# A change to a kernel

A Trainium2 kernel in Tile. Each change is traced through the code before it is run; then its result is given, and at the end why.

## The inputs

From the reference program:

~~~python
D_MODEL = 1024
BATCH = 1
SEQ = 256
DEPTH = 2
GRID_W = 64
CTX_LEN = 256
ROPE_THETA = 10000.0
NORM_EPS = 1e-6
SUBLN_EPS = 1e-5
LN_EPS = 1e-5
Q_BLOCK = 128
A_GROUPS = 8
A_WIDTH = D_MODEL // 2
A_GROUP_DIM = A_WIDTH // A_GROUPS
A_CHUNK = 128
B_HEADS = 4
B_HEAD_DIM = 64
B_V_DIM = 2 * B_HEAD_DIM
B_WIDTH = B_HEADS * B_V_DIM
B_QK = B_HEADS * 2 * B_HEAD_DIM
EVEN_IN = 3 * A_WIDTH + 2 * B_QK + 2 * B_WIDTH
EVEN_MIX = A_WIDTH + B_WIDTH
EVEN_SPLITS = (A_WIDTH, 2 * A_WIDTH, 3 * A_WIDTH, 3 * A_WIDTH + B_QK,
               3 * A_WIDTH + 2 * B_QK, 3 * A_WIDTH + 2 * B_QK + B_WIDTH)
C_HEADS = 8
C_NOPE = 128
C_ROPE = 64
C_V = 128
C_Q_RANK = 256
C_KV_RANK = 128
C_WIDTH = C_HEADS * C_V
ODD_IN = C_Q_RANK + C_KV_RANK + C_ROPE + C_WIDTH
ODD_SPLITS = (C_Q_RANK, C_Q_RANK + C_KV_RANK, C_Q_RANK + C_KV_RANK + C_ROPE)
N_EVEN = (DEPTH + 1) // 2
N_ODD = DEPTH // 2
F32 = jnp.float32
HEAD_DIM = 64
HEADS_A = 8
HEADS_B = 8
HEADS_C = 8
WIDTH = HEADS_A * HEAD_DIM
def setup_inputs(seed=0):
    out = dict(first_inputs(seed))
    for name, value in second_inputs(seed + 1).items():
        if name != "x":
            out[name + "_2"] = value
    return out
def setup_inputs(seed=0):
    import zlib
    import numpy as np
    out = dict(_drawn_inputs(seed))
    spreads = {}
    factors = {'norm_w': 8.0,
     'ada_b': 5.768,
     'a_bs': 8.0,
     'a_ln_w': 8.0,
     'a_ln_b': 8.0,
     'b_lq1': 8.0,
     'b_lk1': 4.053,
     'b_lq2': 189.136,
     'b_lk2': 8.0,
     'b_subln_w': 8.0,
     'c_q_norm_w': 8.0,
     'c_wq_b': 2.697,
     'c_kv_norm_w': 8.0,
     'final_w': 2.702,
     'norm_gain_2': 4.118,
     'forget_bias_2': 2.866}
    for name, (base, spread) in spreads.items():
        noise = np.random.default_rng([zlib.crc32(name.encode()), seed]).standard_normal(out[name].shape)
        drawn = base * np.exp(spread * noise) if base else spread * noise
        out[name] = __import__('jax').numpy.asarray(drawn.astype(out[name].dtype))
    for name, factor in factors.items():
        out[name] = (out[name] * factor).astype(out[name].dtype)
    return out
~~~

## The kernel

This version passes the check below. Parts that the changes do not touch are left out, as marked.

~~~python
import math
from collections import deque
from contextlib import ExitStack
import numpy as np
import concourse.bass as bass
import concourse.tile as tile
from concourse import mybir
from concourse._compat import with_exitstack
import concourse._compat as _compat
def _warn_once_fixed(msg, *args, **kwargs):
    kwargs.pop("level", None)
    pass
_compat.warn_once_per_call_stack = _warn_once_fixed
_compat.log.warn_once_per_call_stack = _warn_once_fixed
try:
    import concourse.bass as _b
    _b.log.warn_once_per_call_stack = _warn_once_fixed
except Exception:
    pass
FT = mybir.dt.float32
FR = mybir.dt.float32r
AF = mybir.ActivationFunctionType
OP = mybir.AluOpType
AX = mybir.AxisListType
D = 1024
S = 256
NT = S // 128
KD = D // 128
BIG = 1e30
LOW = -2e38
GONE = -3e38
TOPK = 64
def _units(w):
    k, n = w.shape
    return w.reshape(k // 256, 2, 128, n // 512, 512).transpose(3, 0, 2, 1, 4).reshape(n // 512, k // 256, 128, 1024)
def _unit1(w):
    k, n = w.shape
    return w.reshape(k // 256, 2, 128, n).transpose(0, 2, 1, 3).reshape(k // 256, 128, 2 * n)
def _fcol(v):
    return v.reshape(-1, 128).T
def _consts():
# ... lines 42 to 57 left out
    sin2 = np.concatenate([-np.sin(a2), np.sin(a2)], axis=1).astype(f32)
    def tok(t):
        return t.reshape(NT, 128, -1).transpose(1, 0, 2).reshape(128, -1)
    big = np.concatenate([np.eye(128, dtype=f32), cmask, ctri, up, tok(cosl), tok(sinl), tok(cos2), tok(sin2)], axis=1)
    sel = np.tile(np.eye(2, dtype=f32), (2, 1))
    return big, sel
def _layout(i):
# ... lines 65 to 74 left out
    o["ada1"] = np.concatenate([_units(i["ada_w"][0][:, 2 * D:]), _units(i["ada_w"][1])])
    o["ew_in"] = _units(i["even_w_in"][0])
    o["a_ws"] = i["a_ws"][0].transpose(2, 0, 1)
    o["rows"] = np.concatenate([i["a_ln_w"][0], i["a_ln_b"][0], i["b_subln_w"][0], i["b_lq1"][0], i["b_lk1"][0],
                                i["b_lq2"][0], i["b_lk2"][0], i["c_q_norm_w"][0], i["c_kv_norm_w"][0]])
    o["rows2"] = np.concatenate([i["final_w"], i["norm_gain_2"][0], i["norm_gain_2"][1], i["final_gain_2"]]).reshape(4, D)
    o["fb"] = i["forget_bias_2"]
    o["ew_out"] = _units(i["even_w_out"][0])
    ow = i["odd_w_in"][0]
    o["ow_in"] = _unit1(ow[:, :448])
    o["ow_z"] = _units(ow[:, 448:])
    wq = i["c_wq_b"][0].reshape(256, 8, 192)
    o["wq"] = _units(np.concatenate([wq[:, :, :128].reshape(256, 1024), wq[:, :, 128:].reshape(256, 512)], axis=1))
    wkv = i["c_wkv_b"][0].reshape(128, 8, 2, 128)
    o["wk"] = wkv[:, :, 0, :].transpose(2, 1, 0).reshape(128, 2, 512).transpose(1, 0, 2)
    o["wv"] = wkv[:, :, 1, :].reshape(128, 2, 512).transpose(1, 0, 2)
    o["ow_out"] = _units(i["odd_w_out"][0])
    w2 = i["w_in_2"]
    o["w2"] = np.stack([_units(np.concatenate([w2[l][:, :6656], w2[l][:, 6736:]], axis=1)) for l in range(2)])
    o["w2m"] = np.stack([_unit1(w2[l][:, 6656:6736]) for l in range(2)])
    o["wb"] = np.stack([np.stack([_units(i["w_branch_2"][l, n]) for n in range(3)]) for l in range(2)])
    o["wo2"] = np.stack([_units(i["w_out_2"][l]) for l in range(2)])
    o["const"], o["sel"] = _consts()
    return {k: np.ascontiguousarray(v) for k, v in o.items()}
@with_exitstack
def kernel_body(ctx: ExitStack, tc: tile.TileContext, A, out):
    nc = tc.nc
    v_, s_, g_, pe = nc.vector, nc.scalar, nc.gpsimd, nc.tensor
    def pool(name, bufs, space=None):
        kw = {"space": space} if space is not None else {}
        return ctx.enter_context(tc.tile_pool(name=name, bufs=bufs, **kw))
    cst = pool("cst", 1)
    wp = pool("wp", 4)
    e8 = pool("e8", 8)
    xp = pool("xp", 1)
    wk = pool("wk", 1)
    sm = pool("sm", 4)
    dr = pool("dr", 2, bass.MemoryType.DRAM)
    pm = pool("pm", 3, bass.MemoryType.PSUM)
    pS = pool("ps", 2, bass.MemoryType.PSUM)
    pT = pool("pt", 2, bass.MemoryType.PSUM)
    pO = pool("po", 1, bass.MemoryType.PSUM)
    NHL = 12
    nbuf = {"t1": 6, "t2": 7, "t4": 4, "t8": 8, "a4": 2}
    def T(tag, shape, name="t", dt=FT):
        return (e8 if tag == "t8" else wk).tile(shape, dt, tag=tag, bufs=nbuf[tag], name=name)
    def bc(ap, shape):
        return ap.to_broadcast(shape)
    def tt(eng, o, a, b, op):
        eng.tensor_tensor(o, a, b, op=op)
    def split(src, shape, hi, lo):
        s_.copy(hi, src)
        tt(v_, lo, src, hi.bitcast(FT), OP.subtract)
    def load_unit(ap, n=1024, lo_eng=None, parts=2):
        raw = wp.tile([128, 1024], FT, tag="raw", bufs=4)
        nc.sync.dma_start(raw[:, :n], ap)
        out = []
        m = n // parts
        for c in range(parts):
            hi = wp.tile([128, 512], FR, tag="hi", bufs=NHL, name="hi")
            lo = wp.tile([128, 512], FR, tag="lo", bufs=NHL, name="lo")
            src = raw[:, c * m:(c + 1) * m]
            s_.copy(hi[:, :m], src)
            tt(lo_eng or v_, lo[:, :m], src, hi[:, :m].bitcast(FT), OP.subtract)
            out.append((hi, lo))
        return out
    main, bg, bg2 = [], deque(), []
    rate = [1]
    AHEAD = 4
    def stage(loads, fn, r=None):
        main.append((loads, fn, r))
    def pump(n=None):
        if bg2:
            next(bg2[0], None)
        for _ in range(rate[0] if n is None else n):
            while bg:
                try:
                    next(bg[0])
                    break
                except StopIteration:
                    bg.popleft()
    deferred = []
    def later(fn):
        deferred.append(fn)
    def flush():
        while deferred:
            deferred.pop(0)()
    def drain():
        flush()
        while bg:
            pump(1)
    def run_main(pre=()):
        pre = list(pre)
        for i, (loads, fn, r) in enumerate(main):
            units = pre + [ld() for ld in loads[len(pre):]]
            pre = [ld() for ld in main[i + 1][0][:AHEAD]] if i + 1 < len(main) else []
            if r is not None:
                rate[0] = r
            fn(units)
    def loads(ap, n=1024):
        return [(lambda u=u: load_unit(ap[u], n)) for u in range(ap.shape[0])]
    def mm3(o, lh, ll, rh, rl, first, last):
        pe.matmul(o, lh, rh, start=first, stop=False)
        pe.matmul(o, lh, rl, start=False, stop=False)
        pe.matmul(o, ll, rh, start=False, stop=last)
    def pcopy(o, a, i):
        if i % 2:
            v_.tensor_copy(o, a)
        else:
            s_.copy(o, a)
    def proj_tok(units, n, xts, evac, c0=0, n1=None):
        n1 = n if n1 is None else n1
        for xh, xl, t0, t in xts:
            ps = pm.tile([128, 512], FT, tag="mm")
            o = ps[:, :n1 - c0]
            nk = 2 * len(units)
            for k in range(nk):
                hi, lo = units[k // 2][k % 2]
                mm3(o, xh[:, k, t0:t0 + 128], xl[:, k, t0:t0 + 128], hi[:, c0:n1], lo[:, c0:n1],
                    k == 0, k == nk - 1)
            flush()
            evac(t, o)
            pump()
    def proj_feat(units, xh, xl, evac, c=0):
        nk = 2 * len(units)
        for cb in range(4):
            ps = pm.tile([128, 512], FT, tag="mm")
            o = ps[:, :S]
            for k in range(nk):
                hi, lo = units[k // 2][k % 2]
                b = cb * 128
                mm3(o, hi[:, b:b + 128], lo[:, b:b + 128], xh[:, k, :], xl[:, k, :], k == 0, k == nk - 1)
            flush()
            evac(c * 4 + cb, o)
            pump()
    cs = cst.tile([128, 384 + 128 + 256 + 256 + 64], FT, name="cs")
    ident = cst.tile([128, 128], FT, name="ident")
    sel = cst.tile([4, 2], FT, name="sel")
    cols = cst.tile([128, 16 + 48 + 8], FT, name="cols")
    cc = cst.tile([128, 8, 2], FT, name="cc")
    nrm = cst.tile([128, 384], FT, name="nrm")
    lrow = T("t2", [128, 384], "lrow")
    ln = T("t4", [128, 1024], "ln")
    s_.dma_start(cc, A["cc"])
    s_.dma_start(ident, A["const"][:, 0:128])
    s_.dma_start(sel, A["sel"])
    s_.dma_start(cols, A["cols"])
    start_units = {}
    def ld0(j):
        start_units["a", j] = [load_unit(A["ada0"][j, u], lo_eng=(g_, v_)[u]) for u in range(2)]
    def ldw(u):
        start_units["w", u] = load_unit(A["ew_in"][1, u])
    h = {nm: T("t8", [128, NT, D], "h_" + nm) for nm in ("x", "ctx")}
    nc.sync.dma_start(h["x"][:, 0, :], A["x"][0])
    ld0(0)
    for nm, t in (("x", 1), ("ctx", 0), ("ctx", 1)):
        nc.sync.dma_start(h[nm][:, t, :], A[nm][t])
    cmask = cs[:, 0:384]
    ctri = cs[:, 384:512]
    up = cs[:, 512:768]
    ones = cst.tile([128, 128], FR, name="ones")
# ... lines 236 to 241 left out
    mhalf = cst.tile([128, 8], FT, name="mhalf")
    v_.memset(mhalf, -0.5)
    def rsqrt_mean(ssq, n, width, eps):
        ms = sm.tile([128, 8], FT, tag="ms")
        v_.tensor_scalar(ms[:, :n], ssq, 1.0 / width, eps, op0=OP.mult, op1=OP.add)
        r = sm.tile([128, 8], FT, tag="rs")
        tt(g_, r[:, :n], ms[:, :n], mhalf[:, :n], OP.pow)
        return r
    def junk():
        return wk.tile([128, 512], mybir.dt.bfloat16, tag="junk", bufs=1, name="junk")
    def sumsq(src, n):
        ssq = sm.tile([128, 1], FT, tag="ssq")
        s_.activation(junk()[:, :n], src, AF.Square, accum_out=ssq)
        return ssq
    ssqs = {}
    def half_ssq(key, c, src):
        if c == 0:
            ssqs[key] = sm.tile([128, 2], FT, tag="ssqh", bufs=6, name="ssqh")
        s_.activation(junk()[:, :512], src, AF.Square, accum_out=ssqs[key][:, c:c + 1])
    def rsqrt_halves(q, eps):
        ms = sm.tile([128, 1], FT, tag="msh", name="msh")
        v_.tensor_scalar(ms, q[:, 0:1], q[:, 1:2], 1.0 / D, op0=OP.add, op1=OP.mult)
        v_.tensor_scalar(ms, ms, eps, None, op0=OP.add)
        r = sm.tile([128, 1], FT, tag="rsh", name="rsh")
        tt(g_, r, ms, mhalf[:, 0:1], OP.pow)
        return r
    ccs = cst.tile([128, 8, 2], FT, name="ccs")
# ... lines 269 to 271 left out
    c4 = cst.tile([128, 8, 4], FR, name="c4")
    v_.tensor_copy(c4[:, :, 0:2], ccs)
    tt(v_, c4[:, :, 2:4], ccs, c4[:, :, 0:2].bitcast(FT), OP.subtract)
    mod = [cst.tile([128, 8, 2, 2], FT, name=f"mod{l}") for l in range(2)]
    gate = [None, None]
    def mod_write(l, k, p2):
        m = mod[l][:, k]
        for i in range(2):
            b = 16 + 24 * l + 8 * i + k
            v_.tensor_scalar(m[:, i, :], p2[:, i, :], cols[:, b:b + 1], None, op0=OP.add)
        v_.tensor_scalar(m[:, 1, :], m[:, 1, :], 1.0, cols[:, l * 8 + k:l * 8 + k + 1], op0=OP.add, op1=OP.mult)
    def ada_block(j):
        units = start_units.pop(("a", j))
        ps = pT.tile([128, 512], FT, tag="pt", name="ps_ada")
# ... lines 286 to 292 left out
        p2 = pO.tile([128, 2, 2], FT, tag="o")
# ... lines 294 to 296 left out
    gcol = [cst.tile([128, 8, 2 - l], FT, name=f"gcol{l}") for l in range(2)]
    DVE_C = ()
    def ada_sums():
        due = None
        for l, c in ((0, 4), (0, 5), (1, 0), (1, 2), (1, 1), (1, 3), (1, 4), (1, 5)):
            nq = 1 if (l == 1 and c > 3) else 2
            acc = T("a4", [128, 2, 512], "acc")
            for u in range(4):
                w = wp.tile([128, 1024], FT, tag="raw", bufs=4, name="adaw")
                nc.sync.dma_start(w, A["ada1"][c + (2 if l else -4), u])
                for k in range(2):
                    if c in DVE_C and u + k > 0:
                        for q in range(nq):
                            v_.scalar_tensor_tensor(acc[:, q, :], w[:, k * 512:(k + 1) * 512],
                                                    ccs[:, 2 * u + k, q:q + 1], acc[:, q, :], op0=OP.mult, op1=OP.add)
                        continue
                    p = acc if u + k == 0 else T("t4", [128, 2, 512], "adap")
                    for q in range(nq):
                        s_.mul(p[:, q, :], w[:, k * 512:(k + 1) * 512], ccs[:, 2 * u + k, q:q + 1])
                    if p is not acc:
                        tt(g_, acc[:, :nq, :], acc[:, :nq, :], p[:, :nq, :], OP.add)
                if u == 3 and due is not None:
                    ada_end(*due)
                    due = None
                yield
            due = (l, c, nq, acc)
        yield
        ada_end(*due)
    def ada_end(l, c, nq, acc):
        red = sm.tile([128, 4, 2], FT, tag="red", bufs=1)
        for q in range(nq):
            pt = pT.tile([128, 4, 128], FT, tag="pt")
# ... lines 329 to 332 left out
        for j in range(4):
            b = 16 + 24 * l + 8 * i + k0 + j
            dst = mod[l][:, k0 + j, i, :] if c < 4 else gcol[l][:, k0 + j, :]
            v_.tensor_scalar(dst, red[:, j, :nq], cols[:, b:b + 1], None, op0=OP.add)
            if i == 1:
                v_.tensor_scalar(dst, dst, 1.0, cols[:, l * 8 + k0 + j:l * 8 + k0 + j + 1], op0=OP.add, op1=OP.mult)
    def make_gate(l):
        gate[l] = T("t8", [128, 2 - l, D], f"gate{l}")
        for q in range(2 - l):
            for c in range(2):
                dg = T("t2", [128, 4, 128], "dg")
                tt(v_, dg, bc(ident[:, None, :], [128, 4, 128]),
                   bc(gcol[l][:, c * 4:(c + 1) * 4, q:q + 1], [128, 4, 128]), OP.mult)
                dh, dl = (T("t2", [128, 512], "dgs", FR) for _ in range(2))
                df = dg.rearrange("p a b -> p (a b)")
                s_.copy(dh, df)
                tt(v_, dl, df, dh.bitcast(FT), OP.subtract)
                p2 = pm.tile([128, 512], FT, tag="mm")
                pe.matmul(p2, ones, dh, start=True, stop=False)
                pe.matmul(p2, ones, dl, start=False, stop=True)
                pcopy(gate[l][:, q, c * 512:(c + 1) * 512], p2, c)
    def norm_rows(src):
        for c in range(2):
            half_ssq("in", c, src[:, c * 512:(c + 1) * 512])
        r = rsqrt_halves(ssqs.pop("in"), 1e-6)
        xs = T("t4", [128, D], "xs")
        v_.tensor_scalar(xs, src, r, None, op0=OP.mult)
        return xs
    def modulate(src, k, l, q, X, sl):
        n = sl.stop - sl.start
        a, b = mod[l][:, k, 1, q:q + 1], mod[l][:, k, 0, q:q + 1]
        f = T("t1", [128, 256], "f")
        v_.tensor_scalar(f[:, :n], src, a, b, op0=OP.mult, op1=OP.add)
        s_.copy(X[0][:, k, sl], f[:, :n])
        tt(v_, X[1][:, k, sl], f[:, :n], X[0][:, k, sl].bitcast(FT), OP.subtract)
    def x_pair(nm, main=True):
        if main:
            return [xp.tile([128, KD, S], FR, tag=f"x{i}", name=f"x{i}_{nm}") for i in range(2)]
        return [T("t8", [128, KD, S], f"x{i}_{nm}", FR) for i in range(2)]
    def transpose_rows(xs, c):
        ps = pT.tile([128, 4, 128], FT, tag="pt")
        for j in range(4):
            pe.transpose(ps[:, j, :], xs[:, c * 512 + j * 128:c * 512 + (j + 1) * 128], ident)
        return ps
    raw_t = {nm: T("t8", [128, KD, S], "raw_" + nm) for nm in ("x", "ctx")}
    ld0(1)
    ldw(0)
    for nm in ("x", "ctx"):
        for t in range(NT):
            xs = norm_rows(h[nm][:, t, :])
            for c in range(2):
                ps = transpose_rows(xs, c)
                pcopy(raw_t[nm][:, c * 4:(c + 1) * 4, t * 128:(t + 1) * 128], ps, c)
    XL, XC = x_pair("l"), x_pair("c", False)
    xt4 = [(XL[0], XL[1], 0, 0), (XL[0], XL[1], 128, 1), (XC[0], XC[1], 0, 2), (XC[0], XC[1], 128, 3)]
    vn = T("t8", [128, 4, 512], "vn")
    ug = T("t8", [128, 4, 512], "ug")
    def ev_v(t, ps):
        s1 = sm.tile([128, 1], FT, tag="s1")
        s_.activation(vn[:, t, :], ps, AF.Gelu, accum_out=s1)
        mu = sm.tile([128, 1], FT, tag="mu")
        v_.tensor_scalar(mu, s1, 1.0 / 512, None, op0=OP.mult)
        v_.tensor_scalar(vn[:, t, :], vn[:, t, :], mu, None, op0=OP.subtract)
        ssq = sumsq(vn[:, t, :], 512)
        r = rsqrt_mean(ssq, 1, 512, 1e-5)
        v_.scalar_tensor_tensor(vn[:, t, :], vn[:, t, :], r[:, 0:1], ln_w, op0=OP.mult, op1=OP.mult)
        tt(v_, vn[:, t, :], vn[:, t, :], ln_b, OP.add)
    ps4 = [pm.tile([128, 512], FT, tag="mm", name=f"ps{t}") for t in range(3)]
    ps4.append(pS.tile([128, 512], FT, tag="s", name="ps3"))
    for j in range(KD):
        if j + 2 < KD:
            ld0(j + 2)
        if j % 2 == 1 and j < KD - 1:
            ldw((j + 1) // 2)
        ada_block(j)
        for q, (nm, X) in enumerate((("x", XL), ("ctx", XC))):
            modulate(raw_t[nm][:, j, :], j, 0, q, X, slice(0, S))
        hi, lo = start_units["w", j // 2][j % 2]
        for xh, xl, t0, t in xt4:
            mm3(ps4[t], xh[:, j, t0:t0 + 128], xl[:, j, t0:t0 + 128], hi, lo, j == 0, j == KD - 1)
    nc.sync.dma_start(ln, A["rows"][0:1024].partition_broadcast(128))
    nc.sync.dma_start(lrow, A["rows"][1024:1408].partition_broadcast(128))
    nc.sync.dma_start(nrm, A["rows"][1408:1792].partition_broadcast(128))
    nc.sync.dma_start(cs, A["const"][:, 128:])
    v_.tensor_copy(ones, cs[:, 640:768])
    def first(units):
        for t in range(4):
            ev_v(t, ps4[t])
    stage([], first)
    def ev_u(t, ps):
        s_.activation(ug[:, t, :], ps, AF.Gelu)
    def tok(n, xts, evac, **kw):
        return lambda units: proj_tok(units, n, xts, evac, **kw)
    stage(loads(A["ew_in"][0]), tok(512, xt4, ev_u))
    lam = cst.tile([128, 4], FT, name="lam")
    sub4 = cst.tile([128, 128], FT, name="sub4")
    lam_init = 0.8 - 0.6 * math.exp(-0.3 * 0)
    def make_lam(units):
        lj = T("t1", [128, 2, 64], "lj")
        for m in range(2):
            b = 128 + 128 * m
            tt(v_, lj[:, m, :], lrow[:, b:b + 64], lrow[:, b + 64:b + 128], OP.mult)
        v_.tensor_reduce(lam[:, 0:2], lj, axis=AX.X, op=OP.add)
        s_.activation(lam[:, 0:2], lam[:, 0:2], AF.Exp)
        tt(v_, lam[:, 2:3], lam[:, 0:1], lam[:, 1:2], OP.subtract)
        v_.tensor_scalar(lam[:, 2:3], lam[:, 2:3], lam_init, None, op0=OP.add)
        v_.tensor_scalar(sub4, subln, 0.5 * (1.0 - lam_init), None, op0=OP.mult)
        bg2.append(ada_sums())
    stage([], make_lam)
    def rope64(dst, src, t, nh):
        n = nh * 64
        tmp = T("t2", [128, 512], "ropet")
        tt(v_, dst.rearrange("p (h d) -> p h d", d=64), src.rearrange("p (h d) -> p h d", d=64),
           bc(cosl[:, t, None, :], [128, nh, 64]), OP.mult)
        s5 = src.rearrange("p (h g a j) -> p h g a j", g=2, a=2, j=16)
        t5 = tmp[:, :n].rearrange("p (h g a j) -> p h g a j", g=2, a=2, j=16)
        sn = sinl[:, t, :].rearrange("p (g a j) -> p g a j", g=2, a=2)
        for a in range(2):
            tt(v_, t5[:, :, :, a, :], s5[:, :, :, 1 - a, :], bc(sn[:, None, :, a, :], [128, nh, 2, 16]), OP.mult)
        tt(v_, dst, dst, tmp[:, :n], OP.add)
    L0 = {}
    def ev_qk(nm, sc):
        def f(t, ps):
            if t == 0:
                L0[nm] = T("t8", [128, 4, 512], nm) if sc else [T("t8", [128, 4, 512], nm, FR) for _ in range(2)]
            dst = L0[nm]
            q = T("t2", [128, 512], "qtok")
            if t < NT:
                rope64(q, ps, t, 8)
            else:
                s_.copy(q, ps)
            def post():
                p4 = transpose_rows(q, 0)
                sl = slice(t * 128, (t + 1) * 128)
                if sc is None:
                    s_.copy(dst[0][:, :, sl], p4)
                    tt(v_, dst[1][:, :, sl], p4, dst[0][:, :, sl].bitcast(FT), OP.subtract)
                else:
                    s_.mul(dst[:, :, sl], p4, sc)
            later(post)
        return f
    def ev_bv(t, ps):
        if t == 0:
            L0["V"] = T("t8", [128, 4, 512], "V")
        pcopy(L0["V"][:, t, :], ps, t)
    def after(fn, *pieces):
        def f(units):
            fn(units)
            for g, c in pieces:
                g(c)
        return f
    stage(loads(A["ew_in"][4]), tok(512, xt4, ev_qk("KT", None)))
    stage(loads(A["ew_in"][5]), tok(512, xt4, ev_bv))
    def mixing():
        ws = T("t4", [128, 8, 128], "ws")
        nc.sync.dma_start(ws, A["a_ws"])
        for g2 in range(4):
            ps = pO.tile([128, 2, 4, 64], FT, tag="o")
            for j in range(2):
                g = g2 * 2 + j
                pe.matmul(ps[:, j], ws[:, g, :], vn[:, :, g * 64:(g + 1) * 64], start=True, stop=True)
                u = ug[:, :, g * 64:(g + 1) * 64]
                v_.scalar_tensor_tensor(u, ps[:, j], cols[:, 64 + g:65 + g], u, op0=OP.add, op1=OP.mult)
            yield
    stage([], lambda units: bg.appendleft(mixing()))
    stage(loads(A["ew_in"][3]), tok(512, xt4, ev_qk("QT", -(64 ** -0.5))))
    def ev_bz(t, ps):
        if t == 0:
            L0["cat_b"] = T("t8", [128, 4, 512], "cat_b")
        z = L0["cat_b"][:, t, :]
        s_.activation(z, ps, AF.Tanh, scale=0.5)
        v_.scalar_tensor_tensor(z, z, 1.0, ps, op0=OP.add, op1=OP.mult)
    def diff_head(t, hd, o_ps, qs):
        KT, V = L0["KT"], L0["V"]
        lat = t < NT
        nk = 512 if lat else 256
        e = T("t4", [128, 2, 512], "e")
        rs = sm.tile([128, 2], FT, tag="rsum")
        for m in range(2):
            r = slice(64 * m, 64 * m + 64)
            s = pS.tile([128, 512], FT, tag="s")
            ks = slice(0, 512) if lat else slice(256, 512)
            mm3(s[:, :nk], qs[0][r, hd, :], qs[1][r, hd, :], KT[0][r, hd, ks], KT[1][r, hd, ks], True, True)
            mn = sm.tile([128, 1], FT, tag="mn")
            v_.tensor_reduce(mn, s[:, :nk], axis=AX.X, op=OP.min)
            s_.activation(e[:, m, :nk], s[:, :nk], AF.Exp, bias=mn, scale=-1.0, accum_out=rs[:, m:m + 1])
        yield
        rr = sm.tile([128, 2], FT, tag="rr")
        v_.reciprocal(rr, rs)
        v_.tensor_scalar(e[:, 0, :nk], e[:, 0, :nk], rr[:, 0:1], None, op0=OP.mult)
        v_.tensor_scalar(e[:, 1, :nk], e[:, 1, :nk], rr[:, 1:2], lam[:, 2:3], op0=OP.mult, op1=OP.mult)
        a = T("t2", [128, 512], "a")
        tt(v_, a[:, :nk], e[:, 0, :nk], e[:, 1, :nk], OP.subtract)
        n = nk // 128
        pt = pT.tile([128, 4, 128], FT, tag="pt")
        for j in range(n):
            pe.transpose(pt[:, j, :], a[:, j * 128:(j + 1) * 128], ident)
        at = T("t2", [128, 4, 128], "at")
        pcopy(at[:, :n], pt[:, :n], hd)
        yield
        for j in range(n):
            kt = j if lat else 2 + j
            pe.matmul(o_ps[:, hd, :], at[:, j, :], V[:, kt, hd * 128:(hd + 1) * 128], start=j == 0, stop=j == n - 1)
    def skew(gens):
        live = []
        gens = iter(gens)
        while True:
            g = next(gens, None)
            if g is not None:
                live.append(g)
            if not live:
                return
            for g in list(live):
                try:
                    next(g)
                except StopIteration:
                    live.remove(g)
            yield
    def diff_all():
        o_ps, qs = {}, {}
        def one(t, hd):
            if hd == 0:
                qs[t] = [T("t2", [128, 4, 128], "qs", FR) for _ in range(2)]
                qt = L0["QT"][:, :, t * 128:(t + 1) * 128]
                s_.copy(qs[t][0], qt)
                tt(v_, qs[t][1], qt, qs[t][0].bitcast(FT), OP.subtract)
                o_ps[t] = pO.tile([128, 4, 128], FT, tag="o", name="o_ps")
            yield from diff_head(t, hd, o_ps[t], qs[t])
            if hd < 3:
                return
            o = o_ps[t]
            ssq = sm.tile([128, 4], FT, tag="ssq4")
            for i in range(4):
                s_.activation(junk()[:, :128], o[:, i, :], AF.Square, accum_out=ssq[:, i:i + 1])
            r = rsqrt_mean(ssq, 4, 128, 1e-5)
            ob = T("t2", [128, 4, 128], "ob")
            for i in range(4):
                v_.scalar_tensor_tensor(ob[:, i, :], o[:, i, :], r[:, i:i + 1], sub4, op0=OP.mult, op1=OP.mult)
            z = L0["cat_b"][:, t, :]
            tt(v_, z, z, ob.rearrange("p h d -> p (h d)"), OP.mult)
        yield from skew(one(t, hd) for t in range(4) for hd in range(4))
    def ev_az(t, ps):
        z = T("t2", [128, 512], "qtok")
        s_.activation(z, ps, AF.Tanh, scale=0.5)
        v_.scalar_tensor_tensor(z, z, 1.0, ps, op0=OP.add, op1=OP.mult)
        v_.scalar_tensor_tensor(ug[:, t, :], z, 0.5, ug[:, t, :], op0=OP.mult, op1=OP.mult)
    stage(loads(A["ew_in"][6]), tok(512, xt4, ev_bz), 2)
    def go_attn(units):
        drain()
        bg.append(diff_all())
    main.insert(len(main) - 1, ([], go_attn, 2))
    stage(loads(A["ew_in"][2]), tok(512, xt4, ev_az), 2)
    def mk_gate(units):
        drain()
        make_gate(0)
    stage([], mk_gate)
    ct4 = []
    def concat(units):
        drain()
        for nm in ("x", "ctx"):
            h[nm] = T("t8", [128, NT, D], "h2_" + nm)
            nc.sync.dma_start(h[nm], A[nm].rearrange("t p d -> p t d"))
        CL, CX = x_pair("catl"), x_pair("catc", False)
        for c, src in ((0, ug), (1, L0["cat_b"])):
            for t in range(4):
                X = CL if t < NT else CX
                p4 = transpose_rows(src[:, t, :], 0)
                sl = slice((t % NT) * 128, (t % NT) * 128 + 128)
                hi, lo = X[0][:, c * 4:c * 4 + 4, sl], X[1][:, c * 4:c * 4 + 4, sl]
                s_.copy(hi, p4)
                tt(v_, lo, p4, hi.bitcast(FT), OP.subtract)
        ct4.extend([(CL[0], CL[1], 0, 0), (CL[0], CL[1], 128, 1), (CX[0], CX[1], 0, 2), (CX[0], CX[1], 128, 3)])
    stage([], concat)
    def gated_res(l, c, then=None):
        def f(t, ps):
            nm, q = ("x", 0) if t < NT else ("ctx", 1)
            d = h[nm][:, t % NT, c * 512:(c + 1) * 512]
            tmp = T("t2", [128, 512], "res")
            tt(v_, tmp, ps, gate[l][:, q, c * 512:(c + 1) * 512], OP.mult)
            tt(v_, d, d, tmp, OP.add)
            if l == 0 or t < NT:
                half_ssq((nm, t % NT), c, d)
            if l == 1:
                if c == 0 and t == 0:
                    B2["fin"] = row_gain(0)
                    B2["h"] = T("t8", [128, NT, D], "hx")
                hw = B2["h"][:, t, c * 512:(c + 1) * 512]
                tt(v_, hw, d, B2["fin"][:, c * 512:(c + 1) * 512], OP.mult)
                half_ssq(("w", t), c, hw)
            if then is not None:
                then(t)
        return f
    X1, B2 = {}, {}
    def row_gain(i):
        gt = T("t4", [128, D], "gain")
        g_.dma_start(gt, A["rows2"][i].partition_broadcast(128))
        return gt
    def norm1(t):
        nm, q = ("x", 0) if t < NT else ("ctx", 1)
        if t % NT == 0:
            X1[nm] = x_pair("1" + nm, q == 0)
        X = X1[nm]
        r = rsqrt_halves(ssqs.pop((nm, t % NT)), 1e-6)
        xs = T("t4", [128, D], "xs")
        sl = slice((t % NT) * 128, (t % NT + 1) * 128)
        for c in range(2):
            cl = slice(c * 512, (c + 1) * 512)
            v_.tensor_scalar(xs[:, cl], h[nm][:, t % NT, cl], r, None, op0=OP.mult)
        def post():
            for c in range(2):
                ps = transpose_rows(xs, c)
                f = T("t2", [128, 4, 128], "f4")
                for j in range(4):
                    k = c * 4 + j
                    s_.activation(f[:, j, :], ps[:, j, :], AF.Identity, bias=mod[1][:, k, 0, q:q + 1],
                                  scale=mod[1][:, k, 1, q:q + 1])
                hi, lo = X[0][:, c * 4:c * 4 + 4, sl], X[1][:, c * 4:c * 4 + 4, sl]
                v_.tensor_copy(hi, f)
                tt(v_, lo, f, hi.bitcast(FT), OP.subtract)
        later(post)
    stage(loads(A["ew_out"][0]), tok(512, ct4, gated_res(0, 0)))
    stage(loads(A["ew_out"][1]), tok(512, ct4, gated_res(0, 1, norm1)))
    O1 = {}
    def ev_in(t, ps):
        if t == 0:
            ckq = T("t8", [128, 4, 512], "ckq", FR)
            O1["cq"] = [ckq[:, i, :].rearrange("p (k t) -> p k t", k=2) for i in range(2)]
            O1["ck"] = [ckq[:, 2 + i, :].rearrange("p (k t) -> p k t", k=4) for i in range(2)]
            ckv = T("t8", [128, 4, 512], "ckv", FR)
            O1["kr"] = [ckv[:, i, :].rearrange("p (k t) -> p k t", k=4) for i in range(2)]
            O1["cv"] = [ckv[:, 2 + i, :].rearrange("p (k t) -> p k t", k=4) for i in range(2)]
        cqT, ckT, krT, cv = O1["cq"], O1["ck"], O1["kr"], O1["cv"]
        o = 256 if t < NT else 0
        kt = t + 2 if t < NT else t - 2
        n = T("t2", [128, 448], "cqn")
        ssq = sm.tile([128, 2], FT, tag="ssq2")
        s_.activation(junk()[:, :128], ps[:, o:o + 128], AF.Square, accum_out=ssq[:, 1:2])
        if t < NT:
            s_.activation(junk()[:, :256], ps[:, 0:256], AF.Square, accum_out=ssq[:, 0:1])
            r = rsqrt_mean(ssq[:, 0:1], 1, 256, 1e-6)
            v_.scalar_tensor_tensor(n[:, 0:256], ps[:, 0:256], r[:, 0:1], qnw, op0=OP.mult, op1=OP.mult)
        r = rsqrt_mean(ssq[:, 1:2], 1, 128, 1e-6)
        v_.scalar_tensor_tensor(n[:, 256:384], ps[:, o:o + 128], r[:, 0:1], kvnw, op0=OP.mult, op1=OP.mult)
        s_.copy(cv[0][:, kt, :], n[:, 256:384])
        tt(v_, cv[1][:, kt, :], n[:, 256:384], cv[0][:, kt, :].bitcast(FT), OP.subtract)
        kr = T("t1", [128, 128], "kr")
        if t < NT:
            rope64(kr[:, 0:64], ps[:, 384:448], t, 1)
        else:
            v_.tensor_copy(kr[:, 0:64], ps[:, 128:192])
        v_.tensor_copy(kr[:, 64:128], kr[:, 0:64])
        def post():
            pt = pT.tile([128, 4, 128], FT, tag="pt")
            if t < NT:
                for i in range(2):
                    pe.transpose(pt[:, i, :], n[:, i * 128:(i + 1) * 128], ident)
            pe.transpose(pt[:, 2, :], n[:, 256:384], ident)
            pe.transpose(pt[:, 3, :], kr, ident)
            if t < NT:
                sl = slice(t * 128, (t + 1) * 128)
                s_.copy(cqT[0][:, :, sl], pt[:, 0:2, :])
                tt(v_, cqT[1][:, :, sl], pt[:, 0:2, :], cqT[0][:, :, sl].bitcast(FT), OP.subtract)
            s_.copy(ckT[0][:, kt, :], pt[:, 2, :])
            tt(v_, ckT[1][:, kt, :], pt[:, 2, :], ckT[0][:, kt, :].bitcast(FT), OP.subtract)
            s_.copy(krT[0][:, kt, :], pt[:, 3, :])
            tt(v_, krT[1][:, kt, :], pt[:, 3, :], krT[0][:, kt, :].bitcast(FT), OP.subtract)
        later(post)
    def odd_in(units):
        XL, XC = X1["x"], X1["ctx"]
        proj_tok(units, 448, [(XL[0], XL[1], 0, 0), (XL[0], XL[1], 128, 1)], ev_in)
        proj_tok(units, 448, [(XC[0], XC[1], 0, 2), (XC[0], XC[1], 128, 3)], ev_in, c0=256)
    def ev_silu_t(dst):
        def f(cb, ps):
            s_.activation(dst[:, cb, :], ps, AF.Tanh, scale=0.5)
            v_.scalar_tensor_tensor(dst[:, cb, :], dst[:, cb, :], 1.0, ps, op0=OP.add, op1=OP.mult)
        return f
    def odd_z(c):
        def f(units):
            if c == 0:
                O1["z"] = T("t8", [128, 8, S], "zT")
            proj_feat(units, X1["x"][0], X1["x"][1], ev_silu_t(O1["z"]), c)
        return f
    def ev_qr(t, ps):
# ... lines 716 to 723 left out
        def post():
            qs = q2.rearrange("p h a d -> p (h a d)").bitcast(FT)
            for c in range(2):
                pcopy(O1["qr"][:, c * 4:c * 4 + 4, t * 128:(t + 1) * 128], transpose_rows(qs, c), c)
        later(post)
    def odd_qr(units):
        c = O1["cq"]
        proj_tok(units, 512, [(c[0], c[1], 0, 0), (c[0], c[1], 128, 1)], ev_qr)
    def hl(tag, src, name):
        t = T(tag, [128, 2, S], name, FR)
        s_.copy(t[:, 0, :], src)
        tt(v_, t[:, 1, :], src, t[:, 0, :].bitcast(FT), OP.subtract)
        return t
    def odd_qn(c):
        def f(units):
            if c == 0:
                O1["qp"] = [T("t8", [128, 8, S], f"qp{i}", FR) for i in range(2)]
            wk_hi, wk_lo = units[1][0]
            def ev(cb, ps):
                qn = hl("t2", ps, "qn")
                def post():
                    b = slice(cb % 4 * 128, cb % 4 * 128 + 128)
                    p = pm.tile([128, 512], FT, tag="mm", name="qp")
                    mm3(p[:, :S], wk_hi[:, b], wk_lo[:, b], qn[:, 0, :], qn[:, 1, :], True, True)
                    qh, ql = (x[:, cb, :] for x in O1["qp"])
                    s_.mul(qh, p[:, :S], -sc1)
                    v_.scalar_tensor_tensor(ql, p[:, :S], -sc1, qh.bitcast(FT), op0=OP.mult, op1=OP.subtract)
                later(post)
            proj_feat(units[:1], O1["cq"][0], O1["cq"][1], ev, c)
            if c == 1:
                flush()
        return f
    sc1 = (128 + 64) ** -0.5
    def mla_head(hd):
# ... lines 758 to 761 left out
        for t in range(NT):
            sl = slice(t * 128, (t + 1) * 128)
            s = (pS if t == 0 else pm).tile([128, 512], FT, tag="s" if t == 0 else "mm", name="s")
# ... lines 765 to 767 left out
            mx = sm.tile([128, 1], FT, tag="mn")
            v_.tensor_reduce(mx, s, axis=AX.X, op=OP.min)
            e = T("t2", [128, 512], "a")
            rs = sm.tile([128, 2], FT, tag="rsum")
            s_.activation(e, s, AF.Exp, bias=mx, scale=-1.0, accum_out=rs[:, 0:1])
            rr = sm.tile([128, 2], FT, tag="rr")
            v_.reciprocal(rr[:, 0:1], rs[:, 0:1])
            s_.mul(e, e, rr[:, 0:1])
            es.append(e)
        yield
        ph, pl = (T("t4", [128, 4, S], "pt_sb", FR) for _ in range(2))
# ... lines 779 to 784 left out
        o = pO.tile([128, S], FT, tag="o")
# ... lines 786 to 791 left out
        OT = O1["o"]
        wh, wl = O1["wv"][hd // 4][0]
        b = slice(hd % 4 * 128, (hd % 4 + 1) * 128)
        ov = pm.tile([128, 512], FT, tag="mm", name="ov")[:, :S]
# ... lines 796 to 800 left out
    def mla_go(units):
        O1["wv"] = units
        bg.append(skew(mla_head(hd) for hd in range(8)))
    stage(loads(A["ow_in"], 896), odd_in, 0)
    stage(loads(A["ow_z"][0]), odd_z(0), 0)
    stage(loads(A["wq"][2]), odd_qr)
    for c in range(2):
        stage([lambda c=c: load_unit(A["wq"][c, 0]), lambda c=c: load_unit(A["wk"][c], 512, parts=1)], odd_qn(c))
    stage([lambda c=c: load_unit(A["wv"][c], 512, parts=1) for c in range(2)], mla_go)
    stage(loads(A["ow_z"][1]), after(odd_z(1), (make_gate, 1)), 1)
    stage([], lambda units: drain())
    def norm2(l, t, r=None):
        if t == 0:
            B2["X"] = x_pair("b2")
        X = B2["X"]
        if r is None:
            r = rsqrt_halves(ssqs.pop(("h", t)), 1e-6)
        xs = T("t4", [128, D], "xs")
# ... lines 819 to 822 left out
        def post():
            for c in range(2):
                ps = transpose_rows(xs, c)
                hi, lo = X[0][:, c * 4:c * 4 + 4, sl], X[1][:, c * 4:c * 4 + 4, sl]
                s_.copy(hi, ps)
                tt(v_, lo, ps, hi.bitcast(FT), OP.subtract)
        later(post)
    def between(t):
# ... lines 831 to 834 left out
        m = sm.tile([128, 2], FT, tag="mb", name="mb")
# ... lines 836 to 838 left out
        r2 = sm.tile([128, 2], FT, tag="r2b", name="r2b")
# ... lines 840 to 843 left out
    def odd_out(c, then=None):
        def f(units):
            OT = O1["o"]
            proj_tok(units, 512, [(OT[0], OT[1], 0, 0), (OT[0], OT[1], 128, 1)], gated_res(1, c, then))
        return f
    stage(loads(A["ow_out"][0]), odd_out(0))
    stage(loads(A["ow_out"][1]), odd_out(1, between))
    def rope16(dst, src, t, nh):
        s3 = src.rearrange("p (h d) -> p h d", d=64)
        d3 = dst.rearrange("p (h d) -> p h d", d=64)
        ab = T("t1", [128, 2, 8, 16], "rab")
        a, b = ab[:, 0], ab[:, 1]
        tt(v_, a[:, :nh], s3[:, :, 0:16], bc(cos2[:, t, None, :], [128, nh, 16]), OP.mult)
        for i in range(2):
            tt(v_, b[:, :nh, 8 * i:8 * i + 8], s3[:, :, 8 - 8 * i:16 - 8 * i],
               bc(sin2[:, t, None, 8 * i:8 * i + 8], [128, nh, 8]), OP.mult)
        tt(v_, d3[:, :, 0:16], a[:, :nh], b[:, :nh], OP.add)
    kbd = []
    RATE = (3, 1, 1)
    def layer2(l):
        Y = {}
        def xts():
            X = B2["X"]
            return [(X[0], X[1], 0, 0), (X[0], X[1], 128, 1)]
        def w2(c, fn, r=None):
            stage(loads(A["w2"][l, c]), fn, r)
        def toks(n, evac):
            return lambda units: proj_tok(units, n, xts(), evac)
        def feats(evac, c=0):
            return lambda units: proj_feat(units, B2["X"][0], B2["X"][1], evac, c)
        def ev_rope(get):
            def f(t, ps):
                dst = get(t)[:, t, :]
                s_.copy(dst, ps)
                rope16(dst, ps, t, 8)
            return f
        def q_split(src, sc):
            q = T("t2", [128, 2, S], "qs", FR)
            s_.mul(q[:, 0, :], src, sc)
            v_.scalar_tensor_tensor(q[:, 1, :], src, sc, q[:, 0, :].bitcast(FT), op0=OP.mult, op1=OP.subtract)
            return q
        def k_split(src, i):
            kb = kbd[i]
            for hh in range(2):
                r = slice(64 * hh, 64 * hh + 64)
                k2 = src[r].rearrange("p (k c) -> p k c", k=2)
                s_.copy(kb[r, 0, :, hh, :], k2)
                tt(v_, kb[r, 1, :, hh, :], k2, kb[r, 0, :, hh, :].bitcast(FT), OP.subtract)
            return kb
        def pair_scores(q, kb):
            s0 = pS.tile([128, 512], FT, tag="s", name="s0")
            k0, k1 = (kb[:, i].rearrange("p k h c -> p (k h c)") for i in range(2))
            mm3(s0[:, 0:256], q[:, 0, 0:128], q[:, 1, 0:128], k0[:, 0:256], k1[:, 0:256], True, True)
            s1 = pS.tile([128, 512], FT, tag="s", name="s1")
            mm3(s1, q[:, 0, 128:256], q[:, 1, 128:256], k0, k1, True, True)
            s1 = s1.rearrange("p (k h c) -> p k h c", k=2, h=2)
            return lambda hh: (s0[:, hh * 128:hh * 128 + 128], s1[:, :, hh, :])
        def hviews(x):
            return x[:, 0:128], x[:, 128:384].rearrange("p (k c) -> p k c", k=2)
        def get_qi(t):
            if t == 0:
                Y["qi"] = T("t4", [128, NT, 512], "qi")
            return Y["qi"]
        w2(12, toks(512, ev_rope(get_qi)), 0)
        def ev_misc(t, ps):
            if t == 0:
                dsa = T("a4", [128, 1024], "dsa")
                Y["isc"], Y["dbias"], Y["kiT"] = dsa[:, 0:384], dsa[:, 384:768], dsa[:, 768:1024]
                Y["wi"] = sm.tile([128, NT, 8], FT, tag="wi", bufs=1, name="wi")
                Y["fl"] = sm.tile([128, NT, 8], FT, tag="fl", bufs=1, name="fl")
                Y["fb"] = sm.tile([128, 8], FT, tag="fb", bufs=1, name="fb")
# ... lines 915 to 921 left out
            pt = pT.tile([128, 4, 128], FT, tag="pt")
            pe.transpose(pt[:, 0, :], k, ident)
            v_.tensor_copy(Y["kiT"][:, t * 128:(t + 1) * 128], pt[:, 0, :])
        def misc(units):
            xh, xl = B2["X"]
            ps = pm.tile([128, 512], FT, tag="mm")
# ... lines 928 to 933 left out
            pt = pT.tile([128, 4, 128], FT, tag="pt")
            for t in range(NT):
                pe.transpose(pt[:, t, 0:80], m[:, t * 128:(t + 1) * 128], ident[0:80, 0:80])
            for t in range(NT):
                ev_misc(t, pt[:, t, 0:80])
            bg.append(select())
            bg.append(fox_sum())
        stage(loads(A["w2m"][l], 160), misc, 0)
        def fox_sum():
            fl = Y["fl"]
            def t16(tag):
                return sm.tile([128, NT, 8], FT, tag=tag, bufs=1, name=tag)
# ... lines 946 to 961 left out
            cps = pO.tile([8, S], FT, tag="o")
# ... lines 963 to 966 left out
            Y["cd"] = dr.tile([8, S], FT, tag="cd", name="cd")
            g_.dma_start(Y["cd"], cT)
            yield
        def fox_bias(hd):
            b = T("t1", [128, 384], "fbias")
            cd = Y["cd"]
            g_.dma_start(b[:, 0:128], cd[hd, 0:128].partition_broadcast(128))
            g_.dma_start(b[:, 128:384], cd[hd].partition_broadcast(128))
            for c in (0, 256):
                tt(g_, b[:, c:c + 128], b[:, c:c + 128], cmask[:, 0:128], OP.add)
            return b
        def select():
# ... lines 979 to 981 left out
            def one(pr):
                pt = pT.tile([128, 4, 128], FT, tag="pt")
# ... lines 984 to 988 left out
                for hh in range(2):
# ... lines 990 to 993 left out
                    for t, sl in halves:
                        w = wi[:, t, hd:hd + 1]
                        if hd == 0:
                            v_.tensor_scalar(isc[:, sl], rl[:, sl], w, None, op0=OP.mult)
                        else:
                            v_.scalar_tensor_tensor(isc[:, sl], rl[:, sl], w, isc[:, sl], op0=OP.mult, op1=OP.add)
            yield from skew(one(pr) for pr in range(4))
            for b in (0, 256):
                tt(v_, isc[:, b:b + 128], isc[:, b:b + 128], ctri, OP.add)
            for _ in range(TOPK // 8):
                for t, sl in halves:
                    m8 = sm.tile([128, 8], FT, tag="m8")
# ... lines 1006 to 1011 left out
        def attention(n):
            QK, V, gT, O = Y["QK", n], Y["V", n], Y["gT", n], Y["O", n]
            def one(pr):
                bias = [cmask if n == 0 else Y["dbias"] if n == 1 else fox_bias(pr * 2 + hh) for hh in range(2)]
                if n < 2:
                    pt = pT.tile([128, 4, 128], FT, tag="pt")
                    for i in range(4):
                        pe.transpose(pt[:, i, :], QK[:, i // 2, i % 2, pr * 128:(pr + 1) * 128], ident)
                    qk = pt.rearrange("p (i t) c -> p i (t c)", i=2)
                else:
                    qk = QK[:, :, pr, :]
                q, kb = q_split(qk[:, 0, :], -(64 ** -0.5)), k_split(qk[:, 1, :], pr % 2)
# ... lines 1024 to 1026 left out
                for hh in range(2):
                    e = T("t2", [128, 512], "a")[:, 0:384]
                    mn = sm.tile([128, 2], FT, tag="mn2")
                    rs = sm.tile([128, 2], FT, tag="rsum")
# ... lines 1031 to 1035 left out
                    rr = sm.tile([128, 2], FT, tag="rr")
                    v_.reciprocal(rr, rs)
                    for t, sl in enumerate((slice(0, 128), slice(128, 384))):
                        v_.tensor_scalar(e[:, sl], e[:, sl], rr[:, t:t + 1], None, op0=OP.mult)
                    es.append(e)
                yield
                ps = []
                for hh in range(2):
                    pt = pT.tile([128, 4, 128], FT, tag="pt")
# ... lines 1045 to 1047 left out
                    pcopy(p.rearrange("p (j q) -> p j q", j=3), pt[:, 0:3, :], hh)
                    ps.append(p)
                yield
                o = pO.tile([128, S], FT, tag="o", name="o")
# ... lines 1052 to 1061 left out
        for n in range(3):
            def get(i, n=n):
                def f(t):
                    if t == 0 and i == 0:
                        Y["QK", n] = T("t8", [128, 2, NT, 512], "QK")
                    return Y["QK", n][:, i]
                return f
            def ev_c(i, n=n):
                def f(cb, ps):
                    if cb == 0 and i == 0:
                        Y["QK", n] = T("t8", [128, 2, 4, S], "QK")
                    pcopy(Y["QK", n][:, i, cb, :], ps, cb + i)
                return f
            def ev_v2(t, ps, n=n):
                if t == 0:
                    VG = T("t8", [128, 8, S], "VG")
                    Y["V", n] = VG[:, 0:4, :].rearrange("p a b -> p (a b)").rearrange("p (t n) -> p t n", t=NT)
                    Y["gT", n] = VG[:, 4:8, :]
                pcopy(Y["V", n][:, t, :], ps, t)
            def ev_g2(cb, ps, n=n):
                ev_silu_t(Y["gT", n])(cb, ps)
            def start_attn(units, n=n):
                O2 = T("t8", [128, 8, S], "O2", FR)
                Y["O", n] = [O2[:, 0:4, :], O2[:, 4:8, :]]
                bg.append(attention(n))
            for i in range(2):
                w2(4 * n + i, toks(512, ev_rope(get(i))) if n < 2 else feats(ev_c(i)), RATE[n])
            w2(4 * n + 2, toks(512, ev_v2))
            w2(4 * n + 3, feats(ev_g2))
            stage([], start_attn)
        for n in range(3):
            for c in range(2):
                def merge(units, n=n, c=c):
                    if c == 0:
                        Y["tm", n] = T("t8", [128, 8, S], "tm")
                    tm = Y["tm", n]
                    proj_feat(units, B2["X"][0], B2["X"][1],
                              lambda cb, ps: s_.activation(tm[:, cb, :], ps, AF.Tanh, scale=0.5), c)
                w2(13 + 2 * n + c, merge, 1)
            def ev_y(cb, ps, n=n):
# ... lines 1102 to 1113 left out
                if n == 2:
                    M = Y["M"]
                    s_.copy(M[0][:, cb, :], mg[:, cb, :])
                    tt(v_, M[1][:, cb, :], mg[:, cb, :], M[0][:, cb, :].bitcast(FT), OP.subtract)
            for c in range(2):
                def branch(units, n=n, c=c):
                    if n == 2:
                        drain()
                    O = Y["O", n]
                    proj_feat(units, O[0], O[1], lambda cb, ps: ev_y(cb, ps, n), c)
                stage(loads(A["wb"][l, n, c]), branch)
        def res(c):
            def f(t, ps):
                d = B2["h"][:, t, c * 512:(c + 1) * 512]
                if c == 0 and t == 0:
                    B2["gain" if l == 0 else "fin"] = row_gain(2 if l == 0 else 3)
                v_.scalar_tensor_tensor(d, ps, 0.25, d, op0=OP.mult, op1=OP.add)
                half_ssq(("h", t), c, d)
                if c == 1 and l == 0:
                    norm2(1, t)
                if c == 1 and l == 1:
                    last(t)
            return f
        for c in range(2):
            def fin(units, c=c):
                M = Y["M"]
                proj_tok(units, 512, [(M[0], M[1], 0, 0), (M[0], M[1], 128, 1)], res(c))
            stage(loads(A["wo2"][l, c]), fin)
    def last(t):
        r = rsqrt_halves(ssqs.pop(("h", t)), 1e-6)
        y = T("t4", [128, D], "y")
        for c in range(2):
            cl = slice(c * 512, (c + 1) * 512)
            v_.scalar_tensor_tensor(y[:, cl], B2["h"][:, t, cl], r, B2["fin"][:, cl], op0=OP.mult, op1=OP.mult)
            nc.sync.dma_start(out[t * 128:(t + 1) * 128, cl], y[:, cl])
    def mk_kbd(units):
        for i in range(2):
            kb = T("a4", [128, 2, 2, 2, 128], "kbd", FR) if i == 0 else cst.tile([128, 2, 2, 2, 128], FR, name="kbd1")
            z = T("t2", [128, 512], "zero")
            g_.memset(z, 0.0)
            for c in range(2):
                v_.tensor_copy(kb[:, c].rearrange("p k h c -> p (k h c)"), z)
            kbd.append(kb)
    main.insert(len(main) - 2, ([], mk_kbd, None))
    layer2(0)
    layer2(1)
    run_main()
def kernel(**inputs):
# ... lines 1162 to 1167 left out
    for name, a in _layout(inputs).items():
        arrays[f"in_{name}_dram"] = a
        aps[name] = nc.dram_tensor(f"in_{name}_dram", a.shape, _mybir.dt.from_np(a.dtype), kind="ExternalInput").ap()
    out = nc.dram_tensor("out_0_dram", (S, D), _mybir.dt.from_np(np.dtype("float32")), kind="ExternalOutput").ap()
# ... lines 1172 to 1176 left out
~~~

## The check

Each version is built for the chip and then run in the instruction-level simulator with its race detector on. The run must end, and the outputs must be finite and agree with the reference within bounds. A version can fail by a data race, a semaphore race, a deadlock, NaN or inf, wrong values, a read of memory that it has not written, or a refusal by the build. The simulator fills memory that was never written with NaN and refuses most reads of bytes that still belong to an earlier tile. Tile gives a tile its slot at its first write; tiles of one tag take their slots in the order in which the code first writes them, while other ready work may be reordered; a deadlock over slots is found when the kernel is built.

## Change 1, to the kernel above

~~~diff
--- before.py
+++ after.py
@@ -139,13 +139,14 @@
             out.append((hi, lo))
         return out
     main, bg, bg2 = [], deque(), []
-    rate = [1]
+    rate = [1, 1]
     AHEAD = 4
     def stage(loads, fn, r=None):
         main.append((loads, fn, r))
     def pump(n=None):
-        if bg2:
-            next(bg2[0], None)
+        for _ in range(rate[1] if n is None else 0):
+            if bg2:
+                next(bg2[0], None)
         for _ in range(rate[0] if n is None else n):
             while bg:
                 try:
@@ -169,7 +170,7 @@
             units = pre + [ld() for ld in loads[len(pre):]]
             pre = [ld() for ld in main[i + 1][0][:AHEAD]] if i + 1 < len(main) else []
             if r is not None:
-                rate[0] = r
+                rate[:2] = r if isinstance(r, tuple) else (r, 1)
             fn(units)
     def loads(ap, n=1024):
         return [(lambda u=u: load_unit(ap[u], n)) for u in range(ap.shape[0])]
@@ -418,6 +419,7 @@
     def first(units):
         for t in range(4):
             ev_v(t, ps4[t])
+        bg2.append(ada_sums())
     stage([], first)
     def ev_u(t, ps):
         s_.activation(ug[:, t, :], ps, AF.Gelu)
@@ -437,7 +439,6 @@
         tt(v_, lam[:, 2:3], lam[:, 0:1], lam[:, 1:2], OP.subtract)
         v_.tensor_scalar(lam[:, 2:3], lam[:, 2:3], lam_init, None, op0=OP.add)
         v_.tensor_scalar(sub4, subln, 0.5 * (1.0 - lam_init), None, op0=OP.mult)
-        bg2.append(ada_sums())
     stage([], make_lam)
     def rope64(dst, src, t, nh):
         n = nh * 64
@@ -451,6 +452,7 @@
             tt(v_, t5[:, :, :, a, :], s5[:, :, :, 1 - a, :], bc(sn[:, None, :, a, :], [128, nh, 2, 16]), OP.mult)
         tt(v_, dst, dst, tmp[:, :n], OP.add)
     L0 = {}
+    R2 = (0, 0, 3, 1)
     def ev_qk(nm, sc):
         def f(t, ps):
             if t == 0:
@@ -576,12 +578,12 @@
         s_.activation(z, ps, AF.Tanh, scale=0.5)
         v_.scalar_tensor_tensor(z, z, 1.0, ps, op0=OP.add, op1=OP.mult)
         v_.scalar_tensor_tensor(ug[:, t, :], z, 0.5, ug[:, t, :], op0=OP.mult, op1=OP.mult)
-    stage(loads(A["ew_in"][6]), tok(512, xt4, ev_bz), 2)
+    stage(loads(A["ew_in"][6]), tok(512, xt4, ev_bz), (2, R2[0]))
     def go_attn(units):
         drain()
         bg.append(diff_all())
-    main.insert(len(main) - 1, ([], go_attn, 2))
-    stage(loads(A["ew_in"][2]), tok(512, xt4, ev_az), 2)
+    main.insert(len(main) - 1, ([], go_attn, (2, R2[0])))
+    stage(loads(A["ew_in"][2]), tok(512, xt4, ev_az), (2, R2[1]))
     def mk_gate(units):
         drain()
         make_gate(0)
@@ -650,8 +652,8 @@
                 v_.tensor_copy(hi, f)
                 tt(v_, lo, f, hi.bitcast(FT), OP.subtract)
         later(post)
-    stage(loads(A["ew_out"][0]), tok(512, ct4, gated_res(0, 0)))
-    stage(loads(A["ew_out"][1]), tok(512, ct4, gated_res(0, 1, norm1)))
+    stage(loads(A["ew_out"][0]), tok(512, ct4, gated_res(0, 0)), (1, R2[2]))
+    stage(loads(A["ew_out"][1]), tok(512, ct4, gated_res(0, 1, norm1)), (1, R2[3]))
     O1 = {}
     def ev_in(t, ps):
         if t == 0:
~~~

### Trace

1. The hunks, in order.
 - `rate = [1, 1]`; `pump` steps `bg2[0]` `rate[1]` times if `n is None`, else not at all.
 - `run_main`: `rate[:2] = r if isinstance(r, tuple) else (r, 1)`.
 - `first` appends `ada_sums()` to `bg2`; `make_lam` no longer does.
 - `R2 = (0, 0, 3, 1)`, used as the second rate of the `ew_in[6]`, `go_attn`, `ew_in[2]`, `ew_out[0]` and `ew_out[1]` stages.
 - Memory affected through the moved work: tags `raw` (4 slots), `a4` (2), `t4` (4), `red` (1), `pt` (2 PSUM tiles); the tiles `mod[1]` and `gcol[l]`. No shapes or instructions change, only where the `ada_sums` steps are emitted.

2. Python mechanics. `rate[:2] = (2, 0)` replaces both entries; an int such as `0` at `odd_in` gives `[0, 1]`. `r is None` leaves the pair standing. `R2` is bound right after `L0 = {}`, before the first `stage` that uses it. `next(bg2[0], None)` on an exhausted generator returns None. In `rate[1] if n is None else 0`, `drain` calls `pump(1)`, so `bg2` now stands still during drains.

3. The step schedule of `ada_sums`. Each `next` runs one `u`, so step s handles block (s-1)//4, u=(s-1)%4. The line `if u == 3 and due is not None: ada_end(*due)` closes block b in step 4b+8. The list order is (0,4), (0,5), (1,0), (1,2), (1,1), (1,3), (1,4), (1,5), hence closings at steps 8, 12, 16, 20, 24, 28, 32. The last block closes after the extra `yield` (step 33), in step 34.

4. Does `make_gate(0)` find `gcol[0]` written? Stage order, after `main.insert(len(main) - 1, ...)`: first, ug, make_lam, KT, V, mixing, QT, go_attn, bz, az, mk_gate. `proj_tok` pumps once per `t`, four times a stage. With `rate[1]=1`: ug 1–4, KT 5–8, V 9–12, QT 13–16. Then go_attn sets `(2, 0)`, bz and az give 0 steps, and the drains give 0. At mk_gate 16 steps are done. Blocks (0,4) and (0,5) closed at 8 and 12, so both halves of `gcol[0]` are emitted before `make_gate(0)` reads `gcol[l][:, c * 4:(c + 1) * 4, q:q + 1]`. Four steps to spare.

5. Does `norm1` find all of `mod[1]`? Its `post` reads `mod[1][:, k, 0, ...]` and `mod[1][:, k, 1, ...]` for k 0..7, which needs the four blocks with c<4, the last closing at step 28. `ew_out[0]` with `(1, 3)`: four pumps of three steps, 17–28. So step 28 is the very last step of that stage. In `ew_out[1]` the first `post` is queued by `norm1(0)` and runs at the `flush()` of t=1, after pump step 29. The margin is one step at the stage end plus one pump; the write is emitted first, and Tile then makes the read depend on it. A reader emitted before the writer would have been the failure; the counts exclude that.

6. Does `make_gate(1)` find `gcol[1]`? `ew_out[1]` gives steps 29–32, closing (1,4). `odd_in` sets `[0, 1]` and pumps 2+2 times: 33 and 34, closing (1,5). `make_gate(1)` runs after `odd_z(1)`, well later. This one holds comfortably.

7. The earlier start: what do the first steps read? `ccs`, and `A["ada1"]`. `ccs` is read by the unchanged `c4` code before `run_main`, and its writing lines are left out. The first `ada_end` (step 8) falls in the KT stage; its middle lines are left out, but `ones` and `cols` are filled before `run_main`, and make_lam has been emitted before KT.

8. Slots of `t4`: in the ug stage `ln` may still hold one. Its readers are the two lines with `ln_w` and `ln_b` in `ev_v`, all emitted in `first` before any `adap` tile. They need nothing from `ada_sums`, so the slot frees. `lrow` is tag `t2` and untouched until make_lam reads it; the ug stage writes no `t2` tile.

9. Slots of `a4`: acc of block b+2 is first written in step 4b+9; acc of block b is last read in step 4b+8. Two slots suffice at rate 3 too, since the order inside the generator is unchanged. `kbd` and `dsa` take `a4` only after step 34: `mk_kbd` is inserted two stages before the end of the list then standing, before `ow_out[0]`. `red` (1 slot) is consumed inside each `ada_end`.

10. Could three `raw` tiles per pump close a slot cycle? At the start of `ew_out[0]`, eight `hi` tiles are held and the next stage's preload wants eight more, with 12 slots. So two preloaded `raw` tiles may wait until the matmuls of `ew_out[0]` end. Those matmuls and `gated_res(0, 0)` need `pm`, `t2`, `gate[0]` and `h`, none of which waits on an `adaw` tile emitted in this stage. The waiting tiles therefore always clear, and each `adaw` tile is read by `s_.mul` in its own step. The same holds for ug, where `ev_u` touches only `ug`. In `ew_out[1]` the `xs` tiles of `t4` follow `adap` tiles whose chains end in `acc` and were emitted earlier; the matmul of each `t` does not need them.

11. PSUM: `ada_end` takes a `pt` tile for each `q` and fills `red` through left-out lines. At steps 20, 24 and 28 these fall after `evac` in `ew_out[0]`, where no `post` is pending, as `gated_res(0, 0)` calls no `later`. The tiles are separate and Tile orders same-bank engine pairs.

12. Background rates. `diff_all` gets 2 steps a pump as before, and `drain` in `mk_gate` finishes it. Mixing gets 4 pumps in QT, then go_attn's drain. At `ew_out` the queue `bg` is empty, so rate 1 instead of 2 alters nothing.

13. Weighing: no fault was found. The riskiest access is `post` in `norm1` reading `mod[1]`, closed by `(1, R2[2])` with `R2[2] = 3`, which brings the generator to step 28 before `ew_out[1]` begins. Residual doubt lies with the scheduler's slot search and the left-out lines of `ada_end`. The version is expected to pass.

Verdict before the run: it passes the check (chance of passing: 91 in 100).

### Result

The version passed the check.

## Why change 1 passed

A near version read memory that it had not written, or went out of bounds:

~~~text
RuntimeError: Attempt to read data for sbuf tensor mod1_136 (id: 31) accessed memory that's uninitialized
~~~

From that version to this one:

~~~diff
--- before.py
+++ after.py
@@ -453,5 +453,5 @@
         tt(v_, dst, dst, tmp[:, :n], OP.add)
     L0 = {}
-    R2 = (0, 0, 2, 1)
+    R2 = (0, 0, 3, 1)
     def ev_qk(nm, sc):
         def f(t, ps):
~~~

The tightest place is `norm1`'s `post`, which uses `mod[1][:, k, 0, q:q + 1]` and `mod[1][:, k, 1, q:q + 1]` as bias and scale for all eight `k`. The four blocks that fill `mod[1]`, `(1, 0), (1, 2), (1, 1), (1, 3)`, close at generator steps 16, 20, 24 and 28. Rates (1 each) in ug, KT, V and QT give 16 steps; `R2[0]` and `R2[1]` are 0, and the drains call `pump(1)`, which no longer steps `bg2`.

With `R2[2] = 3` the four pumps of `ew_out[0]` run steps 17 to 28, so `(1, 3)` is written before `ew_out[1]` begins. The first `post` is flushed at t=1, after step 29.

With `R2[2] = 2` the same stage stops at step 24, and one pump of `ew_out[1]` reaches 25. The `post` is then emitted before the write of `(1, 3)`, so nothing orders the read after it. The message fits: a read of `mod1_136`, uninitialized. It does not name the reader; `post` in `norm1` is the likely one.

The rule is how Tile builds dependencies: emission order fixes which write a read depends on, and in this code that order is set by counting generator steps.

On a chip. No chip run of this version is shown, and a pass in the simulator leaves that open.

The trace in hindsight. The forecast was right. Step 5 decided it: it counted 28 steps by the end of `ew_out[0]` against the `post` flushed at t=1. The near run confirms that this count is what matters.

One phrase in step 5 is false: "margin is one step at the stage end plus one pump". Recounted, step 28 is the last step of that stage, so nothing is spare there; the only spare step is 29, the pump before the flush.

The other counts hold: 16 steps at mk_gate, closings at 8 to 32 by fours and then 34, eight `hi` tiles in 12 slots.

Steps 7 and 11 rested partly on left-out lines (`ccs`, `ada_end`). The pass settles the slot doubts for this build and simulator only.

To carry over. When a change alters how often a background generator is stepped, or which drains step it, count its steps up to the emission of each reader of what it writes; a reader emitted before its write gets no dependency on it.
